# A change to a kernel

A Trainium2 kernel in Tile. Each change is traced through the code before it is run; then its result is given, and at the end why.

## The inputs

From the reference program:

~~~python
D_MODEL = 1024
BATCH = 1
SEQ = 512
DEPTH = 1
D_MIX = 2 * D_MODEL
D_POOL = D_MIX // 2
D_MLSTM = D_MIX - D_POOL
POOL_WINDOWS = (2, 4, 8, 16)
N_POOL_GROUPS = len(POOL_WINDOWS)
POOL_GROUP_DIM = D_POOL // N_POOL_GROUPS
N_HEADS = 4
HEAD_DIM = D_MLSTM // N_HEADS
QKV_BLOCK = 4
N_QKV_BLOCKS = D_MLSTM // QKV_BLOCK
CONV_WIDTH = 5
CHUNK = 128
N_DIRS = 2
EPS = 1e-6
NEG_INF = -1e30
DEPTH_2 = 2
N_MIXERS = 2
HEAD_DIM_2 = 64
ROPE_THETA = 10000.0
NORM_EPS = 1e-6
NSA_HEADS = 16
NSA_KV_HEADS = 4
CMP_LEN = 32
CMP_STRIDE = 16
CMP_HIDDEN = 256
SLC_LEN = 64
SLC_TOPK = 16
WIN_LEN = 512
FORCE_BONUS = 1e4
SLC_Q_CHUNK = 16
NSA_IN_DIM = NSA_HEADS * HEAD_DIM_2 + 6 * NSA_KV_HEADS * HEAD_DIM_2 + 3 * NSA_HEADS
SWA_HEADS = 16
SWA_KV_HEADS = 2
SWA_WINDOW = 128
SWA_IN_DIM = SWA_HEADS * HEAD_DIM_2 + 2 * SWA_KV_HEADS * HEAD_DIM_2
Q_BLOCK = 128
D_FF = 2816
CONV_WIDTH_2 = 3
N_A = (DEPTH_2 + 1) // 2
N_B = DEPTH_2 // 2
_drawn_inputs = setup_inputs
def setup_inputs(seed=0):
    out = dict(first_inputs(seed))
    for name, value in second_inputs(seed + 1).items():
        if name != "x":
            out[name + "_2"] = value
    return out
def setup_inputs(seed=0):
    import zlib
    import numpy as np
    out = dict(_drawn_inputs(seed))
    spreads = {}
    factors = {'conv_b': 3.187,
     'nsa_cmp_pe_2': 6.799,
     'nsa_gate_b_2': 3.787,
     'swa_b_qkv_2': 2.982,
     'swa_sinks_2': 59.28,
     'swa_b_o_2': 23.921,
     'ffn_conv_b_2': 3.977,
     'norm_mix_2': 6.056,
     'norm_ffn_2': 2.712,
     'norm_final_2': 7.768}
    for name, (base, spread) in spreads.items():
        noise = np.random.default_rng([zlib.crc32(name.encode()), seed]).standard_normal(out[name].shape)
        drawn = base * np.exp(spread * noise) if base else spread * noise
        out[name] = __import__('jax').numpy.asarray(drawn.astype(out[name].dtype))
    for name, factor in factors.items():
        out[name] = (out[name] * factor).astype(out[name].dtype)
    return out
~~~

## The kernel

This version passes the check below. Parts that the changes do not touch are left out, as marked.

~~~python
from contextlib import ExitStack
import numpy as np
import concourse.bacc as bacc
import concourse.bass as bass
import concourse.tile as tile
from concourse import mybir
from concourse.bass_utils import run_bass_kernel_spmd
from concourse.masks import make_identity
F32 = mybir.dt.float32
F32R = mybir.dt.float32r
BF16 = mybir.dt.bfloat16
I32 = mybir.dt.int32
AF = mybir.ActivationFunctionType
OP = mybir.AluOpType
AX = mybir.AxisListType.X
PSUM = bass.MemoryType.PSUM
D = 1024
T = 512
NT = 4
KC = 8
DFF = 2816
NF = DFF // 128
SEGS = ((0, 8), (8, 8), (16, 6))
EPS = 1e-6
NEG = -1e30
POOL_WINDOWS = (2, 4, 8, 16)
class Model:
    def __init__(self, ctx, tc, a, out, stop=None):
        self.ctx, self.tc, self.nc, self.a, self.out = ctx, tc, tc.nc, a, out
        nc = tc.nc
        self.uid = 0
        self.rot_ps = 0
        self.wpool = False
        con = self.con = ctx.enter_context(tc.tile_pool(name="con", bufs=1))
        self.per = ctx.enter_context(tc.tile_pool(name="per", bufs=1))
        self.wp = ctx.enter_context(tc.tile_pool(name="wp", bufs=1))
        self.ps = ctx.enter_context(tc.tile_pool(name="ps", bufs=1, space=PSUM))
        self.H = self.per.tile([128, KC, T], F32, name="H")
        self.first_loads()
        self.ident = con.tile([128, 128], F32, name="ident")
        make_identity(nc, self.ident)
        self.identb = con.tile([128, 128], BF16, name="identb")
        make_identity(nc, self.identb)
        self.ones = con.tile([128, 1], F32, name="ones")
        nc.gpsimd.memset(self.ones, 1.0)
    def first_loads(self):
        nc, a = self.nc, self.a
        vec = self.con.tile([128, a["vecs"].shape[1]], F32, name="vec")
        nc.scalar.dma_start(vec, a["vecs"])
        nc.sync.dma_start(self.H[:, 0:1, :], a["xT"][:, 0:1, :])
        self.first = self.unit(a["w_in"], 0)
        for k0, k1 in ((1, 2), (2, 4), (4, 6), (6, 8)):
            nc.sync.dma_start(self.H[:, k0:k1, :], a["xT"][:, k0:k1, :])
        self.vec, self.voff = vec, VOFF
    def v(self, name, i=0, n=1):
        o = self.voff[name][0] + i
        return self.vec[:, o:o + n]
    def n(self, s):
        self.uid += 1
        return f"{s}{self.uid}"
    def psum(self, tag, bufs, shape=(128, 512)):
        return self.ps.tile(list(shape), F32, name=self.n(tag), tag=tag, bufs=bufs)
    def mm_ps(self, shape=(128, 512)):
        return self.psum("mm", 2, shape)
    def tp_ps(self, shape=(128, 512)):
        return self.psum("tp", 2, shape)
    def s_ps(self, shape=(128, 512)):
        return self.psum("S", 3, shape)
    def o_ps(self, shape=(128, 512)):
        return self.psum("po", 1, shape)
    def wide_ps(self, shape=(128, 512)):
        self.rot_ps = (self.rot_ps + 1) % 6
        return (self.mm_ps, self.s_ps, self.s_ps, self.mm_ps, self.s_ps, self.o_ps)[self.rot_ps](shape)
    def raw(self, dram, i, cols=1024):
        r = self.wp.tile([128, 1024], F32, name=self.n("wr"), tag="wr", bufs=3)
        self.nc.sync.dma_start(r[:, :cols], dram[i])
        return r
    def unit(self, dram, i, cols=1024):
        nc = self.nc
        r = self.raw(dram, i, cols)
        h = self.wp.tile([128, 1024], F32R, name=self.n("wh"), tag="wh", bufs=3)
        l = self.wp.tile([128, 1024], F32R, name=self.n("wl"), tag="wl", bufs=3)
        nc.scalar.copy(h[:, :cols], r[:, :cols])
        (nc.gpsimd if self.wpool else nc.vector).tensor_tensor(l[:, :cols], r[:, :cols], h[:, :cols], op=OP.subtract)
        return h, l
    def mm3(self, ps, wh, wl, xh, xl, first, last):
        mm = self.nc.tensor.matmul
        mm(ps, wh, xh, start=first, stop=False)
        mm(ps, wh, xl, start=False, stop=False)
        mm(ps, wl, xh, start=False, stop=last)
    def linear(self, dram, i, xh, xl, nk=KC, m=128, wide=False, pre=None, n=T):
        wh, wl = pre or self.unit(dram, i, nk * m)
        ps = self.wide_ps() if wide else self.mm_ps()
        for k in range(nk):
            c = slice(k * m, (k + 1) * m)
            self.mm3(ps[:m, :n], wh[:, c], wl[:, c], xh[k], xl[k], k == 0, k == nk - 1)
        return ps
    def split(self, src, pool, tag, bufs, shape=(128, 512), scale=None):
        nc = self.nc
        h = pool.tile(list(shape), F32R, name=self.n(tag + "h"), tag=tag + "h", bufs=bufs)
        l = pool.tile(list(shape), F32R, name=self.n(tag + "l"), tag=tag + "l", bufs=bufs)
        self.split_into(h, l, src, scale)
        return h, l
    def split_into(self, h, l, src, scale=None):
        nc = self.nc
        if scale is None:
            nc.scalar.copy(h, src)
            nc.vector.tensor_tensor(l, src, h, op=OP.subtract)
        else:
            nc.scalar.activation(h, src, AF.Copy, scale=scale)
            nc.vector.scalar_tensor_tensor(l, src, scale, h, op0=OP.mult, op1=OP.subtract)
    def newton(self, var, n):
        nc, V = self.nc, self.nc.vector
        t = lambda s, d=F32: self.con.tile([128, n], d, name=self.n(s), tag=s, bufs=2)
        yi, y, hv, q = t("nwi", I32), t("nwy"), t("nwh"), t("nwq")
        V.tensor_single_scalar(yi, var.bitcast(I32), 1, op=OP.logical_shift_right)
        V.tensor_scalar(y.bitcast(I32), yi, -1, 0x5F3759DF, op0=OP.mult, op1=OP.add)
        V.tensor_scalar(hv, var, -0.5, None, op0=OP.mult)
        for it in range(3):
            V.tensor_tensor(q, y, y, op=OP.mult)
            V.tensor_tensor(q, q, hv, op=OP.mult)
            V.scalar_tensor_tensor(y, q, 1.5, y, op0=OP.add, op1=OP.mult)
        return y
    def colsum(self, acc):
        ps = self.tp_ps([128, NT])
        for j in range(NT):
            self.nc.tensor.matmul(ps[:, j:j + 1], acc[:, j * 128:(j + 1) * 128], self.ones,
                                  start=True, stop=True)
        return ps
    def bcast(self, col, out):
        ps = self.tp_ps()
        for j in range(NT):
            self.nc.tensor.matmul(ps[:, j * 128:(j + 1) * 128],
                                  col[:, j:j + 1].to_broadcast([128, 128]), self.ident,
                                  start=True, stop=True)
        self.nc.scalar.copy(out, ps)
    def rstd(self, acc):
        ps = self.colsum(acc)
        var = self.con.tile([128, NT], F32, name=self.n("var"), tag="var", bufs=2)
        self.nc.vector.tensor_scalar(var, ps, 1.0 / D, EPS, op0=OP.mult, op1=OP.add)
        return self.newton(var, NT)
    def xin(self, k, gain):
        nc = self.nc
        h = self.per.tile([128, T], F32R, name=self.n("xh"), tag="xh", bufs=KC)
        l = self.per.tile([128, T], F32R, name=self.n("xl"), tag="xl", bufs=KC)
        self.split_into(h, l, self.H[:, k, :], gain)
        return h, l
    def accsq(self, k, acc, scale=None):
        nc = self.nc
        dst = self.per.tile([128, T], F32, name=self.n("sq"), tag="sq", bufs=3)
        acc = dst if k == 0 else acc
        if scale is None:
            nc.scalar.activation(dst, self.H[:, k, :], AF.Square)
        else:
            nc.scalar.activation(dst, self.H[:, k, :], AF.Square, scale=scale)
        if k:
            e = nc.vector if k == KC - 1 else nc.gpsimd
            e.tensor_tensor(acc, acc, dst, op=OP.add)
        return acc
    def norm_x(self, gname):
        xs = [self.xin(k, self.v(gname, k)) for k in range(KC)]
        return [x[0] for x in xs], [x[1] for x in xs]
    def norm_r(self):
        acc = None
        for k in range(KC):
            acc = self.accsq(k, acc)
        y = self.rstd(acc)
        rb = self.per.tile([128, T], F32, name=self.n("rb"), tag="rb", bufs=1)
        self.bcast(y, rb)
        return rb
    def first_block(self):
        tc, nc, a = self.tc, self.nc, self.a
        V, G, S, PE = nc.vector, nc.gpsimd, nc.scalar, nc.tensor
        with ExitStack() as ctx:
            lp = ctx.enter_context(tc.tile_pool(name="l0", bufs=1))
            mxp = lp.tile([128, KC, T + 4], F32, name="mxp")
            cc = lp.tile([128, KC, T], F32, name="cc")
# ... lines 178 to 180 left out
            gp_ = l0g.enter_context(tc.tile_pool(name="l0g", bufs=1))
# ... lines 182 to 185 left out
            weff = gp_.tile([128, 16, 100], F32, name="weff")
            G.memset(weff, 0.0)
            for m in range(KC):
                ps = pre[m] if m < 2 else self.linear(a["w_in"], m, xh, xl, wide=True)
                V.tensor_tensor(mxp[:, m, 2:T + 2], ps, rb, op=OP.mult)
                acc = gp_.tile([128, T], F32, name=self.n("cv"), tag="cv", bufs=2)
# ... lines 192 to 206 left out
            with tc.tile_pool(name="l0a", bufs=1) as pp:
                self.pool_mixer(pp, xh, xl, rb)
            with tc.tile_pool(name="l0b", bufs=1) as hp:
                self.mlstm(hp, mxp, cc, xh, xl, rb)
    def fold_gates(self, gp_, weff):
        nc, a = self.nc, self.a
        V = nc.vector
        wg = gp_.tile([128, 24, 4, 16], F32, name="wg")
        co = gp_.tile([128, 24, 4], F32, name="co")
# ... lines 216 to 225 left out
    def gates(self, lp, pp, gps):
        nc = self.nc
        V, G, S, PE = nc.vector, nc.gpsimd, nc.scalar, nc.tensor
        t = lambda s: pp.tile([36, T], F32, name=s)
# ... lines 230 to 233 left out
        S.activation(ex, ex, AF.Exp, scale=-1.0)
        S.activation(ex, ex, AF.Ln, bias=1.0)
# ... lines 236 to 246 left out
        nmh = lp.tile([36, T], F32R, name="nmh")
        nml = lp.tile([36, T], F32R, name="nml")
        S.activation(nmh, M, AF.Copy, scale=-1.0)
        V.scalar_tensor_tensor(nml, M, -1.0, nmh, op0=OP.mult, op1=OP.subtract)
        identr = lp.tile([36, 36], F32R, name="identr")
# ... lines 252 to 257 left out
        gcol = lp.tile([128, NT, 36], F32, name="gcol")
        ecol = lp.tile([128, NT, 36], F32, name="ecol")
# ... lines 260 to 262 left out
    def pool_mixer(self, pp, xh, xl, rb):
        nc, a = self.nc, self.a
        V, G, S, PE = nc.vector, nc.gpsimd, nc.scalar, nc.tensor
        W = T + 16
        pinv = pp.tile([128, 4, 16], F32, name="pinv")
# ... lines 268 to 271 left out
        for g, w in enumerate(POOL_WINDOWS):
# ... lines 273 to 275 left out
            for i in range(2):
                ps = self.linear(a["w_in"], 8 + 4 * g + i, xh, xl, wide=True)
                up = pp.tile([128, W], F32, name=self.n("up"), tag="up", bufs=2)
# ... lines 279 to 282 left out
                for st in range(g + 1):
                    n = pp.tile([128, W], F32, name=self.n("sw"), tag="sw", bufs=3)
# ... lines 285 to 299 left out
            for i in range(2):
                m = 2 * g + i
                ps = self.linear(a["w_in"], 8 + 4 * g + 2 + i, xh, xl, wide=True)
                z = pp.tile([128, T], F32, name=self.n("pz"), tag="pz", bufs=3)
# ... lines 304 to 316 left out
    def mlstm(self, hp, mxp, cc, xh, xl, rb):
        nc, a = self.nc, self.a
        V, G, S, PE = nc.vector, nc.gpsimd, nc.scalar, nc.tensor
        gcol, ecol, nmh, nml, identr = self.gate_tiles
        ST = {}
        def qk(hd):
# ... lines 323 to 340 left out
            vh = hp.tile([128, NT, 258], F32R, name=self.n("vh"), tag="vh", bufs=2)
            vl = hp.tile([128, NT, 258], F32R, name=self.n("vl"), tag="vl", bufs=2)
# ... lines 343 to 353 left out
            mb = hp.tile([128, 2, T], F32, name=self.n("mb"), tag="mb", bufs=1)
# ... lines 355 to 362 left out
        def scores(hd):
            qh, ql, kh, kl, vh, vl, mb = ST[hd]
            P = {}
            for i in range(NT):
# ... lines 367 to 370 left out
                for d in range(2):
                    t0, t1 = (128 * i, T) if d == 0 else (0, 128 * (i + 1))
                    w = t1 - t0
                    e = hp.tile([128, T], F32, name=self.n("e"), tag="e", bufs=4)
# ... lines 375 to 381 left out
                    ph = hp.tile([128, w], F32R, name=self.n("ph"), tag=f"ph{d}{i}", bufs=1)
                    pl = hp.tile([128, w], F32R, name=self.n("pl"), tag=f"pl{d}{i}", bufs=1)
# ... lines 384 to 386 left out
        def values(hd, P):
            qh, ql, kh, kl, vh, vl, mb = ST[hd]
            mv = hp.tile([128, NT, 2], F32, name=self.n("mv"), tag="mv", bufs=2)
            hs = hp.tile([128, NT, 256], F32, name=self.n("hs"), tag="hs", bufs=1)
            for j in range(NT):
                num = []
                rd = hp.tile([128, 2], F32, name=self.n("rd"), tag="rd", bufs=2)
# ... lines 394 to 408 left out
                st = hp.tile([128, 6], F32, name=self.n("st"), tag="st", bufs=2)
# ... lines 410 to 412 left out
        def tail(hd, hs, mv):
            var = hp.tile([128, NT], F32, name=self.n("lv"), tag="lv", bufs=2)
# ... lines 415 to 426 left out
        def mz(m):
            ps = self.linear(a["w_in"], 24 + m, xh, xl)
            V.tensor_tensor(mxp[:, m, 2:T + 2], ps, rb, op=OP.mult)
        def silu(ms):
            for m in ms:
                z = mxp[:, m, 2:T + 2]
                self.tc.keep_in_program_order(S.activation(z, z, AF.Silu))
        qk(0)
        for hd in range(4):
            P = scores(hd)
# ... lines 437 to 455 left out
    def mm3h(self, ps, lh, ll, rh, rl, first, last):
        mm = self.nc.tensor.matmul
        mm(ps, lh, rh, start=first, stop=False)
        mm(ps, lh, rl, start=False, stop=False)
        mm(ps, ll, rh, start=False, stop=last)
    def mid_norm_x(self):
        V = self.nc.vector
        gg = self.con.tile([128, KC], F32, name="gg")
        V.tensor_tensor(gg, self.v("norm_out_g", 0, KC), self.v("norm_mix0", 0, KC), op=OP.mult)
        xh, xl = [], []
        for k in range(KC):
            h, l = self.xin(k, gg[:, k:k + 1])
            xh.append(h)
            xl.append(l)
        return xh, xl
    def mid_norm_r(self):
        V = self.nc.vector
        a1 = a2 = None
        for k in range(KC):
            a1 = self.accsq(k, a1)
            a2 = self.accsq(k, a2, self.v("norm_out_g", k))
        y1 = self.rstd(a1)
        ps = self.colsum(a2)
        v2 = self.con.tile([128, NT], F32, name="v2")
        V.tensor_tensor(v2, y1, y1, op=OP.mult)
        V.tensor_tensor(v2, v2, ps, op=OP.mult)
        V.tensor_scalar(v2, v2, 1.0 / D, EPS, op0=OP.mult, op1=OP.add)
        y2 = self.newton(v2, NT)
        V.tensor_tensor(y2, y2, y1, op=OP.mult)
        rb = self.per.tile([128, T], F32, name=self.n("rb"), tag="rb", bufs=1)
        self.bcast(y2, rb)
        return rb, y1
    def rot_half(self, pool, src):
        r = self.per.tile([128, T], F32, name=self.n("rot"), tag="sq", bufs=3)
        for b in range(4):
            self.nc.sync.dma_start(r[32 * b:32 * b + 32], src[32 * (b ^ 1):32 * (b ^ 1) + 32])
        return r
    def rope(self, pool, ps, cs, out, bias=None):
        V, G, S = self.nc.vector, self.nc.gpsimd, self.nc.scalar
        x = self.per.tile([128, T], F32, name=self.n("sq"), tag="sq", bufs=3)
        if bias is None:
            S.copy(x, ps)
        else:
            S.activation(x, ps, AF.Identity, bias=bias)
            ps = x
        r = self.rot_half(pool, x)
        G.tensor_tensor(r, r, cs[1], op=OP.mult)
        V.tensor_tensor(out, ps, cs[0], op=OP.mult)
        V.tensor_tensor(out, out, r, op=OP.add)
    def dup_k(self, kh, kl, kf, gp):
        V, S = self.nc.vector, self.nc.scalar
        s = slice(64 * gp, 64 * gp + 64)
        o = slice(64 - 64 * gp, 128 - 64 * gp)
        S.activation(kh[s], kf[s], AF.Copy, scale=0.125)
        V.scalar_tensor_tensor(kl[s], kf[s], 0.125, kh[s], op0=OP.mult, op1=OP.subtract)
        S.copy(kh[o], kh[s])
        S.copy(kl[o], kl[s])
    def stack_q(self, pool, qf, par, bufs):
        V, S = self.nc.vector, self.nc.scalar
        qs = pool.tile([128, T], F32R, name=self.n("qs"), tag="qs", bufs=bufs)
        s = slice(64 * par, 64 * par + 64)
        o = slice(64 - 64 * par, 128 - 64 * par)
        S.copy(qs[s], qf[s])
        V.tensor_tensor(qs[o], qf[s], qs[s], op=OP.subtract)
        return qs
    def stack_pair(self, pool, qf, bufs, lbufs):
        nc = self.nc
        a, b = [pool.tile([128, T], F32R, name=self.n("qs"), tag="qs", bufs=bufs) for _ in range(2)]
        lo = pool.tile([128, T], F32R, name=self.n("ql"), tag="ql", bufs=lbufs)
        self.split_into(a, lo, qf)
        for o, i in ((b[64:128], a[64:128]), (b[0:64], lo[64:128]), (a[64:128], lo[0:64])):
            nc.sync.dma_start(o.bitcast(F32), i.bitcast(F32))
        return [a, b]
    def v_nat(self, pool, vT, tag, bufs):
        nc = self.nc
        ps = self.tp_ps([128, NT, 2, 64])
        for j in range(NT):
            nc.tensor.transpose(ps[:, j], vT[:, j * 128:(j + 1) * 128], self.ident)
        v = pool.tile([128, NT, 2, 128], F32R, name=self.n(tag), tag=tag, bufs=bufs)
        self.split_into(v[:, :, :, 0:64], v[:, :, :, 64:128], ps)
        return v
    def attn_consts(self, pool):
        nc = self.nc
        G = nc.gpsimd
        self.caus = pool.tile([128, 128], BF16, name="caus")
        G.memset(self.caus, 0.0)
        G.affine_select(self.caus, self.caus, pattern=[[-1, 128]], base=0, channel_multiplier=1,
                        compare_op=OP.is_ge, fill=NEG)
    def pt_bank(self, pool, srcs):
        ps = self.tp_ps([128, 2, 2, 128])
        for x in range(2):
            for h in range(2):
                self.nc.tensor.transpose(ps[:, x, h, :], srcs[x][h], self.ident)
        return self.split(ps, pool, "pt", 3, shape=(128, 2, 2, 128))
    def pv(self, o, v, ph, pl, first, last):
        self.nc.tensor.matmul(o, v, ph, start=first, stop=False)
        self.nc.tensor.matmul(o, v, pl, start=False, stop=last)
    def o_evac(self, pool, po, oh, ol, jp, cp=None):
        nc = self.nc
        V, S = nc.vector, nc.scalar
        c = slice(256 * jp, 256 * jp + 256)
        t = pool.tile([128, 2, 128], F32, name=self.n("ot"), tag="ot", bufs=2)
        lo, hi = slice(0, 64), slice(64, 128)
        S.copy(t[lo], po[hi, :, 0, :])
        S.copy(t[hi], po[lo, :, 1, :])
        V.tensor_tensor(t[lo], po[lo, :, 0, :], t[lo], op=OP.add)
        V.tensor_tensor(t[hi], po[hi, :, 1, :], t[hi], op=OP.add)
        t = t.rearrange("p j q -> p (j q)")
        if cp is not None:
            V.tensor_tensor(t, cp[:, c], t, op=OP.add)
        self.split_into(oh[:, c], ol[:, c], t)
    def nsa(self):
        tc, nc, a = self.tc, self.nc, self.a
        V, G, S, PE = nc.vector, nc.gpsimd, nc.scalar, nc.tensor
        with tc.tile_pool(name="nsa", bufs=1) as ap:
            self.attn_consts(ap)
            cos = ap.tile([128, T], F32, name="cos")
            sin = ap.tile([128, T], F32, name="sin")
            bd = ap.tile([128, 4, 64], F32, name="bd")
            vbd = ap.tile([64, 4, 128], F32, name="vbd")
            gn = ap.tile([128, NT, 48], F32, name="gn")
            cmb = ap.tile([128, NT, 32], F32, name="cmb")
            rm = ap.tile([128, NT, 2], F32, name="rm")
            G.memset(bd, 0.0)
            G.memset(vbd, 0.0)
            G.memset(cmb, 0.0)
            G.affine_select(cmb, cmb, pattern=[[128, NT], [-16, 32]], base=-31, channel_multiplier=1,
# ... lines 583 to 589 left out
            X = {}
            pre = [self.linear(a["nsa_w"], i, xh, xl, wide=True) for i in range(2)]
# ... lines 592 to 595 left out
            pe = ap.tile([128, 2, 32], F32, name="pe")
            nc.scalar.dma_start(pe, a["cmp_pe"])
            w2 = ap.tile([128, 2, 2, 128], F32, name="w2", tag="pth", bufs=3)
            nc.scalar.dma_start(w2, a["cmp_w2"])
            K, VV, Q, O = {}, {}, {}, {}
            def kproj(hf, wide=False):
                for b in range(2):
                    ps = self.linear(a["nsa_w"], 4 + 8 * hf + b, xh, xl, wide=wide)
                    kf = ap.tile([128, T], F32, name=self.n("kf"), tag="kf", bufs=2)
                    self.rope(ap, ps, cs, kf)
                    for gp in range(2):
                        if b == 0:
                            K[2 * hf + gp] = [ap.tile([128, 2, T], F32R, name=self.n("kd"), tag=x, bufs=2)
                                              for x in ("kdh", "kdl")]
                        kh, kl = K[2 * hf + gp]
                        self.dup_k(kh[:, b], kl[:, b], kf, gp)
            def vproj(hf, wide=False):
                for b in range(2):
                    ps = self.linear(a["nsa_w"], 6 + 8 * hf + b, xh, xl, wide=wide)
                    vT = ap.tile([128, T], F32, name=self.n("vT"), tag="kf", bufs=2)
                    V.tensor_tensor(vT, ps, rb, op=OP.mult)
                    VV[b, hf] = self.v_nat(ap, vT, f"vn{b}", 1)
            def qproj(p, wide=False):
                g = p // 2
                ps = self.linear(a["nsa_w"], 8 + 8 * (p // 4) + p % 4, xh, xl, wide=wide)
                qf = ap.tile([128, T], F32, name=self.n("qf"), tag="kf", bufs=2)
                self.rope(ap, ps, cs, qf)
                q = [self.stack_q(ap, qf, par, 6) for par in range(2)]
                Q[p] = [q, qf]
            def cprobs(p):
                Q[p][1] = self.cmp_probs(ap, p, Q[p][1], bd, gn, cmb, rm)
            def cvals(p):
                Q[p][1] = self.cmp_vals(ap, p, Q[p][1], vbd)
            def att(fill):
                steps = [(p, j) for p in range(8) for j in range(NT)]
                P = {}
# ... lines 632 to 635 left out
                for n, (p, j) in enumerate(steps):
# ... lines 637 to 640 left out
                    if j == 0:
                        if p < 5:
                            oh = ap.tile([128, T], F32R, name=self.n("oh"), tag="oh", bufs=5)
                            ol = ap.tile([128, T], F32R, name=self.n("ol"), tag="ol", bufs=5)
                        else:
                            oh = self.per.tile([128, T], F32R, name=self.n("oh"), tag="xh", bufs=KC)
                            ol = self.per.tile([128, T], F32R, name=self.n("ol"), tag="xl", bufs=KC)
                        O[p] = (oh, ol)
                    if j % 2 == 0:
                        po = self.o_ps([128, 2, 2, 128])
                    self.nsa_vals(ap, p, j, P.pop(n), VV, po)
                    if j % 2 == 1:
                        self.o_evac(ap, po, oh, ol, j // 2, Q[p][1])
            def wo(hf, ms, wide=False):
                oh, ol = zip(*[O[4 * hf + i] for i in range(4)])
                for m in ms:
                    ps = self.linear_half(a["nsa_wo"], hf, m, oh, ol, wide)
                    V.tensor_tensor(self.H[:, m, :], ps, self.H[:, m, :], op=OP.add)
            def cproj(kv, pre=None):
                blk = [ap.tile([128, 8, 124], F32, name=self.n("blk"), tag="p", bufs=4) for _ in range(2)]
                for m in range(2):
                    ps = pre[m] if pre else self.linear(a["nsa_w"], 2 * kv + m, xh, xl, wide=True)
                    f = ap.tile([128, T], F32, name=self.n("cf"), tag="kf", bufs=2)
                    if kv == 0:
                        self.rope(ap, ps, cs, f)
                    else:
                        V.tensor_tensor(f, ps, rb, op=OP.mult)
                    self.cmp_blocks(blk, f, m, pe[:, kv])
                return blk
            def gate_proj():
                ps = self.linear(a["nsa_g"], 0, xh, xl, m=48, wide=True)
                gt = ap.tile([48, T], F32, name="gt", tag="kf", bufs=2)
                V.tensor_tensor(gt, ps[:48], rb[:48], op=OP.mult)
                V.tensor_scalar(gt, gt, self.v("nsa_gate_b")[:48], None, op0=OP.add)
                gp = self.tp_ps([128, NT, 48])
                for j in range(NT):
                    PE.transpose(gp[:, j, :], gt[:, j * 128:(j + 1) * 128], self.ident[:48, :48])
                S.activation(gn, gp, AF.Exp, scale=-1.0)
                V.tensor_scalar(gn, gn, 1.0, None, op0=OP.add)
                V.reciprocal(gn, gn)
            def settle():
                r1 = ap.tile([128, T], F32, name="r1", tag="kf", bufs=2)
                self.bcast(y1, r1)
                for k in range(KC):
                    V.scalar_tensor_tensor(self.H[:, k, :], self.H[:, k, :], self.v("norm_out_g", k), r1,
                                           op0=OP.mult, op1=OP.mult)
            bk = cproj(0, pre)
            bv = cproj(1)
            kproj(0, True)
            self.compress(ap, 0, bk, w2, bd, vbd)
            self.compress(ap, 1, bv, w2, bd, vbd)
            settle()
            gate_proj()
            vproj(0, True)
            qproj(0, True)
            cprobs(0)
            qproj(1)
            cvals(0)
            L = lambda f, *x: (lambda: f(*x))
# ... lines 700 to 702 left out
            add(0, 2, qproj, 2)
            add(0, 2, cvals, 1)
            add(1, 0, qproj, 3)
            add(1, 1, cprobs, 2)
            add(2, 0, qproj, 4)
            add(2, 1, cvals, 2)
            add(2, 1, cprobs, 3)
            add(2, 3, cvals, 3)
            add(3, 0, kproj, 1)
            add(3, 1, cprobs, 4)
            add(3, 3, qproj, 5)
            add(3, 3, cvals, 4)
            add(3, 3, cprobs, 5)
            add(4, 0, vproj, 1)
            add(4, 0, qproj, 6)
            add(4, 2, cvals, 5)
            add(4, 2, cprobs, 6)
            add(5, 1, qproj, 7)
            add(5, 1, cprobs, 7)
            add(5, 2, wo, 0, range(0, 2))
# ... lines 723 to 728 left out
            wo(1, range(8), True)
    def linear_half(self, dram, hf, m, xh, xl, wide=False):
        if m % 2 == 0:
            self.wo = self.unit(dram, 4 * hf + m // 2)
        ps = self.wide_ps() if wide else self.mm_ps()
        for k in range(4):
            c = slice((m % 2) * 512 + k * 128, (m % 2) * 512 + k * 128 + 128)
            self.mm3(ps, self.wo[0][:, c], self.wo[1][:, c], xh[k], xl[k], k == 0, k == 3)
        return ps
    def cmp_probs(self, ap, p, qf, bd, gn, cmb, rm):
        nc = self.nc
        V, G, S, PE = nc.vector, nc.gpsimd, nc.scalar, nc.tensor
        g = p // 2
        sh = [128, NT, 2, 32]
        pc = ap.tile(sh, F32, name=self.n("pc"), tag="pc", bufs=2)
        cs = self.tp_ps(sh)
        for j in range(NT):
            PE.matmul(cs[:, j], qf[:, j * 128:(j + 1) * 128], bd[:, g, :], start=True, stop=True)
        V.tensor_tensor(pc, cs, cmb[:, :, None, :].to_broadcast(sh), op=OP.add)
        mx = ap.tile([128, NT, 2], F32, name=self.n("cmx"), tag="cmx", bufs=2)
        V.tensor_reduce(mx, pc, axis=AX, op=OP.max)
        G.tensor_tensor(pc, pc, mx[:, :, :, None].to_broadcast(sh), op=OP.subtract)
        S.activation(pc, pc, AF.Exp)
        V.tensor_reduce(mx, pc, axis=AX, op=OP.add)
        V.reciprocal(mx, mx)
        gv = gn.rearrange("p j (h b) -> p j h b", b=3)
        V.tensor_tensor(mx, mx, gv[:, :, 2 * p:2 * p + 2, 0], op=OP.mult)
        V.tensor_tensor(mx, mx, rm, op=OP.mult)
        G.tensor_tensor(pc, pc, mx[:, :, :, None].to_broadcast(sh), op=OP.mult)
        return pc
    def cmp_vals(self, ap, p, pc, vbd):
        nc = self.nc
        S, PE = nc.scalar, nc.tensor
# ... lines 762 to 765 left out
        pct = self.per.tile([64, T], F32, name=self.n("pct"), tag="sq", bufs=3)
# ... lines 767 to 769 left out
        cpt = ap.tile([128, T], F32, name=self.n("cpt"), tag="cpt", bufs=2)
        S.copy(cpt, cp)
        return cpt
    def nsa_soft(self, ap, p, j, q, kv, gn):
        nc = self.nc
        V, G, S, PE = nc.vector, nc.gpsimd, nc.scalar, nc.tensor
# ... lines 776 to 778 left out
        nm = ap.tile([128, 2, 2, 2], F32, name=self.n("nm"), tag="nm", bufs=3)
        P = []
        for h in range(2):
            qj = q[h][:, j * 128:(j + 1) * 128]
            t2 = ap.tile([128, 2, T if j > 1 else 256], F32, name=self.n("p"), tag="p" if j > 1 else "p0", bufs=4)
# ... lines 784 to 807 left out
        for h in range(2):
            for b in range(2):
                t = P[2 * h + b]
                if b and h:
                    S.mul(t[:, :w], t[:, :w], nm[:, 1, h, b:b + 1])
                elif b:
# ... lines 814 to 817 left out
    def nsa_vals(self, ap, p, j, P, VV, po):
        g, hf = p // 2, p // 4
        blocks = [(b, i) for i in range(j + 1) for b in range(2)]
        for x in range(0, len(blocks), 2):
            two = blocks[x:x + 2]
            ph, pl = self.pt_bank(ap, [[P[2 * h + b][:, i * 128:(i + 1) * 128] for h in range(2)]
                                       for b, i in two])
            for y, (b, i) in enumerate(two):
                self.pv(po[:, j % 2], VV[b, hf][:, i, g % 2, :], ph[:, y], pl[:, y],
                        x + y == 0, x + y == len(blocks) - 1)
    def cmp_blocks(self, blk, f, m, pe):
        nc = self.nc
        for gp in range(2):
# ... lines 831 to 833 left out
            for lp in range(2):
                for hi in range(2):
                    e = nc.gpsimd if lp and hi else nc.vector
                    o = blk[hi][64 * lp:64 * lp + 64, :, g * 31:(g + 1) * 31]
                    pb = pe[s, 16 * hi + lp:16 * hi + 16:2]
                    e.tensor_tensor(o, fv[:, lp::2, hi:31 + hi], pb[:, :, None].to_broadcast([64, 8, 31]),
                                    op=OP.add)
    def compress(self, pool, kv, blk, w2, bd, vbd):
        nc, a = self.nc, self.a
        V, S, PE = nc.vector, nc.scalar, nc.tensor
        hps = [self.wide_ps([128, 124]) for _ in range(2)]
        for q in range(4):
            w = self.raw(a["cmp_w1"], 4 * kv + q)
            for jj in range(4):
                j = 4 * q + jj
                for m in range(2):
                    PE.matmul(hps[m], w[:, jj * 256 + m * 128:jj * 256 + m * 128 + 128], blk[j // 8][:, j % 8, :],
                              start=(j == 0), stop=(j == 15))
        x = pool.tile([128, 2, 124], F32, name=self.n("gx"), tag="pc", bufs=2)
        t = pool.tile([128, 2, 124], F32, name=self.n("gt_"), tag="pc", bufs=2)
        for m in range(2):
            S.copy(x[:, m], hps[m])
        V.tensor_tensor(t, x, x, op=OP.mult)
        V.tensor_scalar(t, t, 0.044715, 1.0, op0=OP.mult, op1=OP.add)
        V.tensor_tensor(t, t, x, op=OP.mult)
        S.activation(t, t, AF.Tanh, scale=0.7978845608028654)
        V.scalar_tensor_tensor(x, t, 1.0, x, op0=OP.add, op1=OP.mult)
        V.tensor_scalar(x, x, 0.5, None, op0=OP.mult)
        if kv == 0:
            ps = self.tp_ps([128, 4, 31])
            for m in range(2):
                PE.matmul(ps, w2[:, 0, m, :], x[:, m, :], start=(m == 0), stop=(m == 1))
            V.tensor_scalar(bd[0:64, :, 0:31], ps[0:64], 0.125, None, op0=OP.mult)
            V.tensor_scalar(bd[64:128, :, 32:63], ps[64:128], 0.125, None, op0=OP.mult)
        else:
            ps = self.tp_ps([31, 4, 64])
            for g in range(4):
                for m in range(2):
                    PE.matmul(ps[:, g, :], x[:, m, g * 31:(g + 1) * 31], w2[:, 1, m, 0:64],
                              start=(m == 0), stop=(m == 1))
            for h in range(2):
                V.tensor_copy(vbd[32 * h:32 * h + 31, :, h * 64:h * 64 + 64], ps)
    def swa_tables(self):
        tc, nc, a = self.tc, self.nc, self.a
        V, G = nc.vector, nc.gpsimd
        ap = self.swa_early = self.ctx.enter_context(tc.tile_pool(name="swae", bufs=1))
        prev = ap.tile([128, 128], BF16, name="prev")
        G.memset(prev, 0.0)
        G.affine_select(prev, prev, pattern=[[1, 128]], base=-1, channel_multiplier=-1,
                        compare_op=OP.is_ge, fill=NEG)
        self.attn_consts(ap)
        cos = ap.tile([128, T], F32, name="cos")
        sin = ap.tile([128, T], F32, name="sin")
        nc.scalar.dma_start(cos, a["rope"][0])
        nc.scalar.dma_start(sin, a["rope"][1])
        sk = ap.tile([128, 32], F32, name="sk")
        nc.scalar.dma_start(sk[:, 0:16], bass.AP(tensor=a["sinks"].tensor, offset=a["sinks"].offset,
                                              ap=[[0, 128], [1, 16]]))
        self.swa_tabs = (prev, cos, sin, sk)
    def swa(self):
        tc, nc, a = self.tc, self.nc, self.a
        V, G, S, PE = nc.vector, nc.gpsimd, nc.scalar, nc.tensor
        ep = self.swa_early
        prev, cos, sin, sk = self.swa_tabs
        with tc.tile_pool(name="swa", bufs=1) as ap:
            cs = (cos, sin)
            xh, xl = self.norm_x("norm_mix1")
            pre = [self.linear(a["swa_w"], i, xh, xl, wide=True) for i in range(2)]
            rb = self.norm_r()
            Q, O = {}, {}
            def proj(i, wide=False):
                ps = pre[i] if i < 2 else self.linear(a["swa_w"], i, xh, xl, wide=wide)
                t = ep.tile([128, T], F32, name=self.n("pj"), tag="pj", bufs=2)
                V.tensor_tensor(t, ps, rb, op=OP.mult)
                return t
            def qproj(p, wide=False):
                t = proj(2 + p, wide)
                qf = ap.tile([128, T], F32, name=self.n("qf"), tag="qf", bufs=2)
                self.rope(ep, t, cs, qf, bias=self.v("swa_b", p))
                if p:
                    Q[p] = self.stack_pair(ap, qf, 8, 2)
                else:
                    Q[p] = [self.stack_q(ap, qf, par, 8) for par in range(2)]
            def soft(p, j):
                kh, kl = K[p // 4]
# ... lines 919 to 931 left out
                nm = ap.tile([128, 2, 2], F32, name=self.n("nm"), tag="nm", bufs=4)
                V.tensor_reduce(nm[:, 0], sp[:, :, :w], axis=AX, op=OP.max, negate=True)
                t = ap.tile([128, 2, 256], F32, name=self.n("p"), tag="p", bufs=6)
# ... lines 935 to 942 left out
            def vals(p, j, t, po):
# ... lines 944 to 949 left out
                th = ap.tile([128, 2, 2, 128], F32R, name=self.n("pth"), tag="pth", bufs=3)
                tl = ap.tile([128, 2, 2, 128], F32R, name=self.n("ptl"), tag="ptl", bufs=3)
# ... lines 952 to 956 left out
            def att(fill, ahead):
                steps = [(p, j) for p in range(8) for j in range(NT)]
                P = [soft(*x) for x in steps[:ahead]]
                for n, (p, j) in enumerate(steps):
# ... lines 961 to 964 left out
                    if j == 0:
                        if p < 5:
                            oh = ap.tile([128, T], F32R, name=self.n("oh"), tag="oh", bufs=5)
                            ol = ap.tile([128, T], F32R, name=self.n("ol"), tag="ol", bufs=5)
                        else:
                            oh = self.per.tile([128, T], F32R, name=self.n("oh"), tag="xh", bufs=KC)
                            ol = self.per.tile([128, T], F32R, name=self.n("ol"), tag="xl", bufs=KC)
# ... lines 972 to 977 left out
            def wo(g, ms, wide=False):
                oh, ol = zip(*[O[4 * g + i] for i in range(4)])
                for m in ms:
                    ps = self.linear_half(a["swa_wo"], g, m, oh, ol, wide)
                    if g == 0:
                        V.scalar_tensor_tensor(self.H[:, m, :], ps, self.v("swa_b_o", m), self.H[:, m, :],
                                               op0=OP.add, op1=OP.add)
                    else:
                        V.tensor_tensor(self.H[:, m, :], ps, self.H[:, m, :], op=OP.add)
            t = proj(0, True)
            kf = ep.tile([128, T], F32, name="kf")
            self.rope(ep, t, cs, kf, bias=self.v("swa_b", 8))
            K = []
            for gp in range(2):
                K.append([ep.tile([128, T], F32R, name=self.n("kd"), tag=x + str(gp)) for x in ("kdh", "kdl")])
# ... lines 993 to 996 left out
            VV = self.v_nat(ep, t, "vn", 1)
            VZ = ap.tile([128, NT, 2, 128], F32R, name="vz")
# ... lines 999 to 1003 left out
            L = lambda f, *x: (lambda: f(*x))
# ... lines 1005 to 1018 left out
    def ffn(self, l):
        tc, nc, a = self.tc, self.nc, self.a
        V, G, S, PE = nc.vector, nc.gpsimd, nc.scalar, nc.tensor
        if l:
            self.fin = self.ctx.enter_context(tc.tile_pool(name="fin", bufs=1))
        with tc.tile_pool(name=f"ffn{l}", bufs=1) as fp:
# ... lines 1025 to 1028 left out
            def up(seg):
                f0, nf = SEGS[seg]
                gh, gl = [], []
                for f in range(f0, f0 + nf):
                    ps = pre[0] if f == 0 else self.linear(a[f"ffn_gu{l}"], 2 * f, xh, xl, wide=True)
                    t = fp.tile([128, T + 2], F32, name=self.n("fa"), tag="fa", bufs=2)
                    G.memset(t[:, 0:2], 0.0)
                    V.tensor_tensor(t[:, 2:T + 2], ps, rb, op=OP.mult)
                    c = fp.tile([128, T], F32, name=self.n("fc"), tag="fc", bufs=3)
# ... lines 1038 to 1048 left out
            def down(seg, g):
                f0, nf = SEGS[seg]
                for m in range(KC):
                    ps = self.linear(a[f"ffn_d{l}{seg}"], m, g[0], g[1], nk=nf, wide=True)
                    V.tensor_tensor(self.H[:, m, :], ps, self.H[:, m, :], op=OP.add)
            def down_last(g):
                nf = SEGS[2][1]
                for hf in range(2):
                    c = slice(256 * hf, 256 * hf + 256)
                    gh, gl = [[x[:, c] for x in g[i]] for i in range(2)]
                    for m in range(KC):
                        ps = self.linear(a[f"ffn_d{l}2"], m, gh, gl, nk=nf, wide=True, n=256)
                        V.tensor_tensor(self.H[:, m, c], ps[:, :256], self.H[:, m, c], op=OP.add)
                        if hf and m == 3:
                            self.final_half(0)
# ... lines 1064 to 1072 left out
    def final_half(self, hf):
        nc, fp = self.nc, self.fin
        V, G, S, PE = nc.vector, nc.gpsimd, nc.scalar, nc.tensor
# ... lines 1076 to 1078 left out
        for k in range(KC):
            d = fp.tile([128, W], F32, name=self.n("fs"), tag="fs", bufs=3)
# ... lines 1081 to 1085 left out
        ps = self.tp_ps([128, nb])
        for j in range(nb):
            PE.matmul(ps[:, j:j + 1], acc[:, j * 128:(j + 1) * 128], self.ones, start=True, stop=True)
        var = self.con.tile([128, nb], F32, name=self.n("fv"), tag="fv", bufs=2)
# ... lines 1090 to 1095 left out
        rb = fp.tile([128, W], F32, name=self.n("frb"), tag="frb", bufs=2)
# ... lines 1097 to 1107 left out
    def final(self):
        self.final_half(1)
    def dump(self):
        for k in range(KC):
            self.nc.sync.dma_start(self.out[k * 128:(k + 1) * 128, :], self.H[:, k, :])
VECS = [("norm_in_g", 8), ("conv_w", 40), ("conv_b", 8), ("skip_w", 8), ("mh_norm_w", 8), ("pool_scale", 8),
# ... lines 1114 to 1116 left out
VOFF = {}
# ... lines 1118 to 1121 left out
def _build(tc, a, out, stop=None):
    with ExitStack() as ctx:
        m = Model(ctx, tc, a, out)
        stages = [m.first_block, m.nsa, lambda: (m.swa_tables(), m.ffn(0)), m.swa, lambda: m.ffn(1), m.final]
        n = len(stages) if stop is None else stop
        for s in stages[:n]:
            s()
        if n < len(stages):
            m.dump()
def _cols(x):
    x = np.asarray(x).reshape(-1, 128)
    return np.ascontiguousarray(x.T)
def _tiles(w, m=128):
    k, n = w.shape
    return np.ascontiguousarray(
        w.reshape(k // 128, 128, n // m, m).transpose(2, 1, 0, 3).reshape(n // m, 128, (k // 128) * m))
def _halves(w):
    x = w.reshape(2, 4, 128, 4, 2, 128).transpose(0, 3, 2, 4, 1, 5)
    return np.ascontiguousarray(x.reshape(8, 128, 1024))
def _blockdiag(w):
    out = np.zeros((128, 8, 128), w.dtype)
    b = w.reshape(8, 32, 4, 4)
    for n in range(32):
        out[4 * n:4 * n + 4, :, 4 * n:4 * n + 4] = b[:, n].transpose(1, 0, 2)
    return out.reshape(128, 1024)
def layout(i):
    i = {k: np.asarray(x) for k, x in i.items()}
    A = {}
# ... lines 1150 to 1160 left out
    bd = np.stack([_blockdiag(x) for x in (hd[0].transpose(0, 2, 1), hd[1].transpose(0, 2, 1), hd[2])]).reshape(3, 128, 4, 256)
# ... lines 1162 to 1184 left out
    for hf in range(2):
# ... lines 1186 to 1198 left out
    w2 = i["nsa_cmp_w2_2"][0].reshape(2, 2, 128, 64).transpose(2, 0, 1, 3)
# ... lines 1200 to 1226 left out
def _body(tc, *aps, names, stop=None):
    _build(tc, dict(zip(names, aps[:-1])), aps[-1], stop)
def kernel(**inputs):
    A = layout(inputs)
    names = list(A)
    nc = bacc.Bacc("TRN2", target_bir_lowering=False, num_devices=1, dynamic_dma_scratch_size=4096)
    aps = [nc.dram_tensor(n, A[n].shape, mybir.dt.from_np(A[n].dtype), kind="ExternalInput").ap() for n in names]
    out = nc.dram_tensor("out", (D, T), F32, kind="ExternalOutput").ap()
    with tile.TileContext(nc) as tc:
        _body(tc, *aps, out, names=names)
    if not nc.is_finalized():
        nc.finalize()
    r = run_bass_kernel_spmd(nc, [A], core_ids=[0])
    return np.ascontiguousarray(r.results[0]["out"].T)[None]
~~~

## The check

Each version is built for the chip and then run in the instruction-level simulator with its race detector on. The run must end, and the outputs must be finite and agree with the reference within bounds. A version can fail by a data race, a semaphore race, a deadlock, NaN or inf, wrong values, a read of memory that it has not written, or a refusal by the build. The simulator fills memory that was never written with NaN and refuses most reads of bytes that still belong to an earlier tile. Tile gives a tile its slot at its first write; tiles of one tag take their slots in the order in which the code first writes them, while other ready work may be reordered; a deadlock over slots is found when the kernel is built.

## Change 1, to the kernel above

~~~diff
--- before.py
+++ after.py
@@ -31,6 +31,7 @@
         self.uid = 0
         self.rot_ps = 0
         self.wpool = False
+        self.banks = 6
         con = self.con = ctx.enter_context(tc.tile_pool(name="con", bufs=1))
         self.per = ctx.enter_context(tc.tile_pool(name="per", bufs=1))
         self.wp = ctx.enter_context(tc.tile_pool(name="wp", bufs=1))
@@ -69,10 +70,10 @@
     def o_ps(self, shape=(128, 512)):
         return self.psum("po", 1, shape)
     def wide_ps(self, shape=(128, 512)):
-        self.rot_ps = (self.rot_ps + 1) % 6
+        self.rot_ps = (self.rot_ps + 1) % self.banks
         return (self.mm_ps, self.s_ps, self.s_ps, self.mm_ps, self.s_ps, self.o_ps)[self.rot_ps](shape)
     def raw(self, dram, i, cols=1024):
-        r = self.wp.tile([128, 1024], F32, name=self.n("wr"), tag="wr", bufs=3)
+        r = self.wp.tile([128, 1024], F32, name=self.n("wr"), tag="wr", bufs=4)
         self.nc.sync.dma_start(r[:, :cols], dram[i])
         return r
     def unit(self, dram, i, cols=1024):
@@ -587,8 +588,8 @@
             nc.scalar.dma_start(cos, a["rope"][0])
             nc.scalar.dma_start(sin, a["rope"][1])
             xh, xl = self.mid_norm_x()
-            X = {}
-            pre = [self.linear(a["nsa_w"], i, xh, xl, wide=True) for i in range(2)]
+            self.banks = 5
+            pre = [self.linear(a["nsa_w"], i, xh, xl, wide=True) for i in range(3)]
             rb, y1 = self.mid_norm_r()
             for t in (cos, sin):
                 V.tensor_tensor(t, t, rb, op=OP.mult)
@@ -598,8 +599,8 @@
             w2 = ap.tile([128, 2, 2, 128], F32, name="w2", tag="pth", bufs=3)
             nc.scalar.dma_start(w2, a["cmp_w2"])
             K, VV, Q, O = {}, {}, {}, {}
-            def kproj(hf, wide=False):
-                for b in range(2):
+            def kproj(hf, b=None, wide=False):
+                for b in range(2) if b is None else (b,):
                     ps = self.linear(a["nsa_w"], 4 + 8 * hf + b, xh, xl, wide=wide)
                     kf = ap.tile([128, T], F32, name=self.n("kf"), tag="kf", bufs=2)
                     self.rope(ap, ps, cs, kf)
@@ -609,8 +610,8 @@
                                               for x in ("kdh", "kdl")]
                         kh, kl = K[2 * hf + gp]
                         self.dup_k(kh[:, b], kl[:, b], kf, gp)
-            def vproj(hf, wide=False):
-                for b in range(2):
+            def vproj(hf, b=None, wide=False):
+                for b in range(2) if b is None else (b,):
                     ps = self.linear(a["nsa_w"], 6 + 8 * hf + b, xh, xl, wide=wide)
                     vT = ap.tile([128, T], F32, name=self.n("vT"), tag="kf", bufs=2)
                     V.tensor_tensor(vT, ps, rb, op=OP.mult)
@@ -620,7 +621,10 @@
                 ps = self.linear(a["nsa_w"], 8 + 8 * (p // 4) + p % 4, xh, xl, wide=wide)
                 qf = ap.tile([128, T], F32, name=self.n("qf"), tag="kf", bufs=2)
                 self.rope(ap, ps, cs, qf)
-                q = [self.stack_q(ap, qf, par, 6) for par in range(2)]
+                if p > 1:
+                    q = self.stack_pair(ap, qf, 6, 1)
+                else:
+                    q = [self.stack_q(ap, qf, par, 6) for par in range(2)]
                 Q[p] = [q, qf]
             def cprobs(p):
                 Q[p][1] = self.cmp_probs(ap, p, Q[p][1], bd, gn, cmb, rm)
@@ -656,10 +660,11 @@
                 for m in ms:
                     ps = self.linear_half(a["nsa_wo"], hf, m, oh, ol, wide)
                     V.tensor_tensor(self.H[:, m, :], ps, self.H[:, m, :], op=OP.add)
-            def cproj(kv, pre=None):
+            def cproj(kv):
                 blk = [ap.tile([128, 8, 124], F32, name=self.n("blk"), tag="p", bufs=4) for _ in range(2)]
                 for m in range(2):
-                    ps = pre[m] if pre else self.linear(a["nsa_w"], 2 * kv + m, xh, xl, wide=True)
+                    i = 2 * kv + m
+                    ps = pre[i] if i < 3 else self.linear(a["nsa_w"], i, xh, xl, wide=True)
                     f = ap.tile([128, T], F32, name=self.n("cf"), tag="kf", bufs=2)
                     if kv == 0:
                         self.rope(ap, ps, cs, f)
@@ -684,23 +689,36 @@
                 for k in range(KC):
                     V.scalar_tensor_tensor(self.H[:, k, :], self.H[:, k, :], self.v("norm_out_g", k), r1,
                                            op0=OP.mult, op1=OP.mult)
-            bk = cproj(0, pre)
+            bk = cproj(0)
             bv = cproj(1)
-            kproj(0, True)
-            self.compress(ap, 0, bk, w2, bd, vbd)
-            self.compress(ap, 1, bv, w2, bd, vbd)
+            kproj(0, 0, True)
+            ck = self.compress(ap, 0, bk, w2, bd, vbd)
+            cv = self.compress(ap, 1, bv, w2, bd, vbd)
+            kproj(0, 1, True)
+            next(ck)
+            gate_proj()
+            next(ck)
+            vproj(0, 0, True)
+            next(ck)
+            vproj(0, 1, True)
+            next(ck)
+            qproj(0, True)
+            next(cv)
+            next(ck)
             settle()
-            gate_proj()
-            vproj(0, True)
-            qproj(0, True)
+            qproj(1, True)
+            next(cv)
             cprobs(0)
-            qproj(1)
+            qproj(2, True)
+            next(cv)
+            next(cv)
+            next(cv)
+            self.banks = 6
             cvals(0)
             L = lambda f, *x: (lambda: f(*x))
             fill = {}
             add = lambda p, j, f, *x: fill.setdefault(4 * p + j, []).append(L(f, *x))
             add(0, 1, cprobs, 1)
-            add(0, 2, qproj, 2)
             add(0, 2, cvals, 1)
             add(1, 0, qproj, 3)
             add(1, 1, cprobs, 2)
@@ -841,24 +859,26 @@
     def compress(self, pool, kv, blk, w2, bd, vbd):
         nc, a = self.nc, self.a
         V, S, PE = nc.vector, nc.scalar, nc.tensor
-        hps = [self.wide_ps([128, 124]) for _ in range(2)]
+        hps = self.o_ps([128, 2, 124])
         for q in range(4):
             w = self.raw(a["cmp_w1"], 4 * kv + q)
             for jj in range(4):
                 j = 4 * q + jj
                 for m in range(2):
-                    PE.matmul(hps[m], w[:, jj * 256 + m * 128:jj * 256 + m * 128 + 128], blk[j // 8][:, j % 8, :],
-                              start=(j == 0), stop=(j == 15))
+                    PE.matmul(hps[:, m], w[:, jj * 256 + m * 128:jj * 256 + m * 128 + 128], blk[j // 8][:, j % 8, :],
+                              start=(j == 0 and m == 0), stop=(j == 15 and m == 1))
+            if q < 3:
+                yield
         x = pool.tile([128, 2, 124], F32, name=self.n("gx"), tag="pc", bufs=2)
         t = pool.tile([128, 2, 124], F32, name=self.n("gt_"), tag="pc", bufs=2)
-        for m in range(2):
-            S.copy(x[:, m], hps[m])
+        S.copy(x, hps)
         V.tensor_tensor(t, x, x, op=OP.mult)
         V.tensor_scalar(t, t, 0.044715, 1.0, op0=OP.mult, op1=OP.add)
         V.tensor_tensor(t, t, x, op=OP.mult)
         S.activation(t, t, AF.Tanh, scale=0.7978845608028654)
         V.scalar_tensor_tensor(x, t, 1.0, x, op0=OP.add, op1=OP.mult)
         V.tensor_scalar(x, x, 0.5, None, op0=OP.mult)
+        yield
         if kv == 0:
             ps = self.tp_ps([128, 4, 31])
             for m in range(2):
@@ -873,6 +893,7 @@
                               start=(m == 0), stop=(m == 1))
             for h in range(2):
                 V.tensor_copy(vbd[32 * h:32 * h + 31, :, h * 64:h * 64 + 64], ps)
+        yield
     def swa_tables(self):
         tc, nc, a = self.tc, self.nc, self.a
         V, G = nc.vector, nc.gpsimd
~~~

### Trace

1. The diff, in order.
 - `__init__`: adds `self.banks = 6`.
 - `wide_ps`: modulus becomes `self.banks`. This touches PSUM tags `mm` (2), `S` (3), `po` (1).
 - `raw`: tag `wr` goes from 3 to 4 buffers, +4096 B per partition.
 - `nsa`: `X` dropped, `banks = 5`, `pre` holds three projections.
 - `kproj`, `vproj`: optional `b`.
 - `qproj`: `stack_pair(ap, qf, 6, 1)` for p > 1, tags `qs` (6) and new `ql` (1).
 - `cproj`: takes `pre[i]` for i < 3.
 - Schedule: both `compress` calls become generators, stepped between `kproj`, `gate_proj`, `vproj`, `qproj`, `settle`, `cprobs(0)`; `qproj(2)` moves before `att`.
 - `compress`: one `po` tile `[128, 2, 124]`, a single `start` and `stop`, yields; `x` and `t` stay on tag `pc` (2 buffers).

2. `wide_ps` at modulus 5. The indices run 0..4: mm, S, S, mm, S. If `rot_ps` enters as 5, the next is 6 % 5 = 1, legal. Three consecutive picks use at most 2 `mm` (3, 4, 0) or 2 `S`, so `pre` fits. `mid_norm_r` uses only `tp` banks, so holding `pre` does not block `rb`. `po` is not reached by `wide_ps` until `self.banks = 6`. Closed.

3. `cproj` indices. kv=0 uses i = 0, 1 from `pre`; kv=1 uses i = 2 from `pre` and i = 3 from `linear`. All of 0..3 are covered once. `for b in range(2) if b is None else (b,)` evaluates its iterable first. `kproj(0, 0, True)` creates `K[0]` and `K[1]` under `b == 0`, and `kproj(0, 1, True)` finds them. The filler `kproj, 1` gives hf=1 and both b. `X` appears in no other printed line.

4. Generator counts. A generator yields after q = 0, 1, 2, then once after the `V.tensor_scalar(x, x, 0.5...)`, then once at the end: five `next` calls complete it. `ck` gets five, the fifth before `settle()`, so `bd` is written before `cprobs(0)`. `cv` gets one after `qproj(0)`, one after `qproj(1)`, three after `qproj(2)`. `vbd` is therefore written, in code order, before `cvals(0)`. No value is read before being written.

5. The shared accumulator. j=0, m=0 has `start=True`; the Trainium skill's PSUM page says this clears the whole 2 KiB bank's bits over the written quadrants. j=0, m=1 has `start=False` on columns 124..247 and overwrites there. At j=7 both halves add. At j=15 only m=1 carries `stop`, and `S.copy(x, hps)` follows both. 2 * 124 * 4 = 992 B, inside one bank. No other `start` lands in this bank, since `po` has one buffer and `cv`'s tile waits for `ck`'s copy. The arithmetic holds.

6. Tag `p`: the two `blk` pairs take all four buffers. Printed users of `p` are those and `nsa_soft` in `att`, after `cv` has finished. Tag `kf`: qf0, r1, qf1 (in r1's slot), `cprobs(0)` frees qf0, then qf2. qf1 stays for `cprobs, 1` and `qproj, 3` comes after it. Two buffers suffice.

7. `stack_pair` for p=2: `split_into(a, lo, qf)` gives a full high part and low part. Then b[64:128] = high of the upper half, b[0:64] = its low, and a[64:128] = low of the lower half. This matches `stack_q` for par 0 and 1. The pair is within `qs`'s six buffers: q0, q1, q2 use all six, and q3 comes at (1, 0), after step p=0. The DMAs are on sync, with dtype F32 on both sides, so no cast.

8. Tag `pc` has `bufs=2`. The code's order of first writes is:
 - ck.x and ck.t, in `ck`'s fourth step;
 - pc0, in `cprobs(0)`;
 - cv.x and cv.t, in `cv`'s fourth step;
 - later pc tiles.
 Before the change both compress bodies ended before `cprobs(0)`, so no probability tile was live across them. Now pc0 stands between. Question: can cv.x and cv.t both get slots while pc0 lives?

9. Slots. ck.x and ck.t are free after `ck`'s fifth step (the `bd` matmuls). pc0 takes one, call it A. cv.x takes B through `S.copy(x, hps)`. cv.t is first written by `V.tensor_tensor(t, x, x, op=OP.mult)` and needs A or B. B is not free: x is later read by `V.scalar_tensor_tensor(x, t, 1.0, x...)` and by the `vbd` matmuls, both behind t. A is free only when pc0's last reader is done. `Q[p][1] = self.cmp_probs(...)` hands pc0 to `cmp_vals(ap, p, Q[p][1], vbd)`, and `cvals(0)` is written after all three final `next(cv)`. So cv.t waits for a reader that comes later in the code.

10. Can that reader be pulled ahead? Ready work on PE may be reordered, and putting pc0 into transposed form does not need `vbd`. The obstacle is the PSUM tag. `cv`'s fifth step takes `ps = self.tp_ps([31, 4, 64])`, first written by a matmul that reads finished cv.x. Tiles of one tag are first written in code order, so any `tp` tile of `cvals(0)` must follow it. In that case the chain closes:
 - cv.t waits for pc0's release;
 - pc0's release waits for the transposes in `cvals(0)`;
 - those wait for their `tp` tile's turn, behind `cv`'s `tp` tile;
 - that tile waits for cv.x, which waits for cv.t.
 The second `tp` buffer does not help, because the order of first writes is the obstacle.

11. The lines of `cmp_vals` that name the PSUM tag and read `pc` are left out (762 to 765). What is printed is `pct`, `[64, T]` in SBUF, and `cp`, copied to `cpt`. pc is `[128, NT, 2, 32]`, so it likely crosses through PSUM to reach 64 partitions by T. Every printed transpose in this kernel (`v_nat`, `pt_bank`, `gate_proj`) takes `tp_ps`. Only if the left-out lines take another tag could the reader move ahead and break the chain. The need for three live `pc` tiles in two slots is on printed lines either way.

12. Space. +4096 B for `wr` everywhere and +2048 B for `ql` in `nsa`. The printed `nsa`, `per` and `wp` tiles come to about 216,000 B against 225,280 B (224 KiB less the 4096 B of scratch), with small constants beside. `mlstm`, `ffn` and `swa` hold tiles in left-out lines, so no total can be formed there.

13. Weighing. Indices, bank flags, generator counts, `kf`, `qs` and `po` all close. The fault is the slot cycle on `pc`: pc0 is held from `cprobs(0)` to `cvals(0)` while the second compress needs both buffers between them. It is found while the build assigns slots, ahead of any simulated value. The remaining doubt is the hidden PSUM tag in `cmp_vals`. The forecast is a deadlock at build.

Verdict before the run: it deadlocks (chance of passing: 12 in 100).

### Result

The version deadlocked.

~~~text
DeadlockException: Deadlock detected!
Tile gt_785_4196 (needed by I-4198, InstTensorTensor from kernel.py::875) is waiting for a slot of tag 'pc' of pool 'nsa' (bufs=2); all of that tag's slots are held by gx784_4195, pc769_4109.
Tile p846_4460 (needed by I-4467, InstActivation from kernel.py::821) is waiting for a slot of tag 'p0' of pool 'nsa' (bufs=4); all of that tag's slots are held by p792_4227, p794_4236, p797_4252, p799_4261.
Tile S877_4605 (needed by I-4606, InstMatmult from kernel.py::804) is waiting for a slot of tag 'S' of pool 'ps' (bufs=3); all of that tag's slots are held by S847_4461, S849_4470, S875_4596.
Tile mm1020_5236 (needed by I-5237, InstMatmult from kernel.py::89) is waiting for a slot of tag 'mm' of pool 'ps' (bufs=2); all of that tag's slots are held by mm866_4550, mm939_4882.
Tile wh1116_5695 (needed by I-5697, InstTensorCopy from kernel.py::84) is waiting for a slot of tag 'wh' of pool 'wp' (bufs=3); all of that tag's slots are held by wh1018_5232, wh1029_5286, wh1081_5533.
Tile wr1244_6292 (needed by I-6293, InstDMACopy from kernel.py::77) is waiting for a slot of tag 'wr' of pool 'wp' (bufs=4); all of that tag's slots are held by wr1115_5693, wr1122_5734, wr1129_5775, wr1217_6159.
If the tiles on a line above must be live at the same time, raise bufs= for their tag or give some of them another tag.
  line 1256, in kernel: with tile.TileContext(nc) as tc:
~~~

## Trying a fix

Steps 8 to 10 found this fault: pc769_4109 is pc0, gx784_4195 is cv.x, and gt_785_4196 is cv.t, refused at line 875. The repair moves gt_ to tag ptl, idle until att, preserving the interleaving without enlarging pc.

~~~diff
--- before.py
+++ after.py
@@ -871,5 +871,5 @@
                 yield
         x = pool.tile([128, 2, 124], F32, name=self.n("gx"), tag="pc", bufs=2)
-        t = pool.tile([128, 2, 124], F32, name=self.n("gt_"), tag="pc", bufs=2)
+        t = pool.tile([128, 2, 124], F32, name=self.n("gt_"), tag="ptl", bufs=3)
         S.copy(x, hps)
         V.tensor_tensor(t, x, x, op=OP.mult)
~~~

On pc, between `cprobs(0)` and `cvals(0)`, only pc0 and cv.x need to live together, so two slots suffice there. Tag ptl has three slots of 2048 B from pt_bank; each gt_ needs 992 B, so no space is added there. The remaining risks are a hidden use of ptl, the space total that step 12 left open, and faults in the shared accumulator or stack_pair that the deadlock hid. Chance of passing: 82 in 100.

The patched version passed the check.

The pass confirms that moving `gt_` off `pc` cures the deadlock; the patched version was not run on a chip. It keeps the schedule of the change and gives up none of it. Both calls of `compress` share the patched line, so no other place needs mending. That `ptl` is idle until `att` rests on printed lines: the pass shows that no left-out use blocked the build, not that there is none.

## Why change 1 failed

The rule is in the section on the check: Tile gives a slot at a tile's first write, and tiles of one tag are first written in code order. A tag therefore needs as many slots as tiles that must be live together. In the first kernel both `compress` calls ended before `cprobs(0)`, so their two temporaries had tag `pc` to themselves; that order protected these lines.

On a chip. The build stops while the instructions are being ordered, so no program exists and nothing reaches a chip.

The trace in hindsight. The forecast was right. Steps 8 and 9 hold: cv.x and cv.t need both slots while pc0 keeps one for a reader that comes later in the code. Step 10's link through the `tp` order rests on `cmp_vals` lines that are left out, as step 11 says; the message lists no `tp` tile, so that link stays likely. The last sentence of step 11 goes too far with "either way": if that reader could move ahead, pc0 would be released before cv.t needs its slot, and two slots would do. The result does settle that pc0 was not released in time. Step 12 left the totals of other stages open; the patched version enlarges no tag, so its pass shows that the buffers the change added fit.

To carry over. When a helper becomes a generator whose later steps are interleaved with other work, list for each tag it shares which tiles are live between its steps, in order of first write. Here one tile held for a later reader plus two temporaries exceeded two buffers.
